# Two residual mixing layers: gated convolution and pooling, then memory and attention

A Trainium2 kernel in raw Bass, and a series of changes to it. Each change is traced through the code, then its result is given.

The kernel walks 2048 tokens in `NB` = 4 blocks of 512, and each engine runs its own `Fori` over them. The sync queue loads `xin`, and 66 weight units per block into three stages, gpsimd splits each unit into `w_hi` and `w_lo` in two slots, and the PE multiplies high and low parts into eight PSUM banks. The scalar queue computes squares, copies and activations and stores the output rows, while the vector queue does the norms, gates, residual additions and the splits into `y_hi` and `y_lo`. Inside the block loops the order between engines rests on counting semaphores with thresholds built on block times a count per block: `s_unit` and `s_split` for weights, `s_yo` for the split output of the odd layer, `s_fin` for its final additions, `s_store` for the stores.

## The inputs

The reference program's inputs, by name, type and shape:

~~~text
x: float32 [1, 2048, 1024]
even_norm: float32 [1, 1024]
even_w_in: float32 [1, 1024, 3072]
even_conv_w: float32 [1, 3, 512]
even_pool_w: float32 [1, 4, 128, 128]
even_pool_scale: float32 [1, 512]
even_w_out: float32 [1, 1024, 1024]
odd_norm: float32 [1, 1024]
odd_w_in: float32 [1, 1024, 3336]
odd_i_bias: float32 [1, 4]
odd_f_bias: float32 [1, 4]
odd_sinks: float32 [1, 8]
odd_w_out: float32 [1, 1024, 1024]
final_norm: float32 [1024]
~~~

## The kernel

This version passes the check below. Parts that the changes do not touch are left out, as marked.

~~~python
from contextlib import ExitStack
import concourse.bass as bass
from concourse import mybir
F32 = mybir.dt.float32
F32R = mybir.dt.float32r
I32 = mybir.dt.int32
ALU = mybir.AluOpType
ACT = mybir.ActivationFunctionType
AX = mybir.AxisListType
P = 128
D = 1024
S = 2048
TB = 512
NB = S // TB
TT = TB // P
KT = D // P
HALF = D // 2
CONV = 512
GROUPS = 4
HEADS, KVH, HD = 8, 2, 64
MH, MD, ME = 4, 64, 128
EPS = 1e-6
MASKED = -1e30
QSCALE = 0.125
RSQRT_MAGIC = float(0x5F3759DF)
E_XA, E_BG, E_CG, E_GA, E_U, E_GB = (CONV * i for i in range(6))
O_CQ, O_CK, O_CV, O_GC, O_DQ, O_DK, O_DV, O_DI, O_DO = 0, 512, 640, 768, 1280, 1536, 1792, 2304, 2312
O_GD = O_DO + 512
U_CONV, U_POOL, U_EOUT = 0, 16, 24
U_DK, U_DV, U_DQ, U_CK, U_CV, U_CQ, U_DOGD, U_GC, U_OOUT = 32, 34, 38, 40, 41, 42, 46, 54, 58
UNITS = 66
STAGES, SLOTS = 3, 2
OOUT_ORDER = (2, 3, 0, 1)
PIECES = 2 * TT
POOL_SETUP = 69
CONSTS = 10
DVE_STEPS = 319
def trunk(nc, x, even_norm, even_w_in, even_conv_w, even_pool_w, even_pool_scale, even_w_out,
# ... lines 39 to 41 left out
    rows_dram = nc.dram_tensor("gate_rows", [MH, 3, TB], F32, kind="Internal").ap()
    def chan_unit(w, col):
        return [(slice(0, P), w[:, col:col + P].rearrange("(k p) c -> p k c", p=P), None)]
    def head_pair_unit(w, col, j):
        return [(slice(0, P), w[:, col + 256 * g + 64 * j:col + 256 * g + 64 * j + 64]
                 .rearrange("(k p) c -> p k c", p=P), g) for g in range(KVH)]
    def row_unit(w, row, col):
        return [(slice(0, P), w[row:row + 2 * P, col:col + 512].rearrange("(k p) c -> p k c", p=P), "rows")]
    def head_row_unit(w, kp, col):
        return [(slice(64 * g, 64 * g + 64),
                 w[256 * g + 128 * kp:256 * g + 128 * kp + 128, col:col + 512]
                 .rearrange("(k p) c -> p k c", p=64), "rows") for g in range(KVH)]
# ... lines 54 to 74 left out
    with ctx:
        def sb(name, shape, dt=F32):
            return ctx.enter_context(nc.sbuf_tensor(name, shape, dt))
        def sem(name):
            return ctx.enter_context(nc.semaphore(name))
# ... lines 80 to 96 left out
        PW = TB + 16
        conv_u = [proj[:, 5 * PW * i:5 * PW * i + 2 + TB] for i in range(2)]
        conv_y = [proj[:, 5 * PW * i + PW:5 * PW * i + PW + TB] for i in range(2)]
        conv_c = [proj[:, 5 * PW * i + 2 * PW:5 * PW * i + 2 * PW + TB] for i in range(2)]
        conv_t = [proj[:, 5 * PW * i + 3 * PW:5 * PW * i + 3 * PW + TB] for i in range(2)]
        conv_g = [proj[:, 5 * PW * i + 4 * PW:5 * PW * i + 4 * PW + TB] for i in range(2)]
        pool_u = [proj[:, 5 * PW * i:5 * PW * i + PW] for i in range(2)]
        pool_t = [proj[:, 5 * PW * i + PW:5 * PW * i + 2 * PW] for i in range(2)]
        pool_g = [proj[:, 5 * PW * i + 2 * PW:5 * PW * i + 3 * PW] for i in range(2)]
        pool_s = [proj[:, 5 * PW * i + 3 * PW:5 * PW * i + 4 * PW] for i in range(2)]
        pool_d = [proj[:, 5 * PW * i + 4 * PW:5 * PW * i + 5 * PW] for i in range(2)]
        pool_diff = [(pool_s, pool_d)[(g + 1) % 2][g % 2] for g in range(GROUPS)]
        work = sb("work", [P, 8 * TB])
        xs = [work[:, D * i:D * i + D] for i in range(2)]
# ... lines 111 to 158 left out
        bank = [ctx.enter_context(nc.psum_tensor(f"bank{i}", [P, 512], F32)) for i in range(2)]
        pair_a = ctx.enter_context(nc.psum_tensor("pair_a", [P, 2, 512], F32))
        pair_b = ctx.enter_context(nc.psum_tensor("pair_b", [P, 2, 512], F32))
        pair_c = ctx.enter_context(nc.psum_tensor("pair_c", [P, 2, 512], F32))
# ... lines 163 to 171 left out
        s_vset = sem("vec_setup")
        s_sq = sem("squares")
        s_xs = sem("scaled")
        s_xt = sem("transposed")
# ... lines 176 to 182 left out
        s_pool_t = sem("pool_t")
        s_pool_diff = sem("pool_diff")
        s_pool_gate = sem("pool_gate")
        s_gates_tok = sem("gates_tok")
# ... lines 187 to 215 left out
        s_ye = sem("y_even_ready")
        s_yo = sem("y_odd_ready")
        s_pm = sem("pool_product")
        s_res = sem("res_ready")
        s_fin = sem("fin_ready")
        s_norm = sem("out_normed")
        s_store = [sem(f"stored{i}") for i in range(TT)]
        s_gmm = sem("gates_product")
        s_grow = sem("gates_rows")
        s_rowst = sem("rows_stored")
        s_bc = [sem(f"rows_bc{i}") for i in range(2)]
        s_cvt = sem("values_transposed")
        s_ma = sem("mem_scores")
        s_mb = sem("mem_products")
        s_aa = sem("att_scores")
        s_ab = sem("att_transposed")
        s_ac = sem("att_values")
        block = ctx.enter_context(nc.Block())
        def wait_unit(eng, b, u):
            eng.wait_ge(s_unit, b * UNITS + u + 1 + SLOTS)
        @block.sync
        def _(sp):
            def load_unit(i):
                for parts, src, kind in units[i]:
                    dst = stage[i % STAGES]
                    if kind == "rows":
                        d = dst[parts, :].rearrange("p (k c) -> p k c", k=2)
                    else:
                        d = dst[parts, :].rearrange("p (k c) -> p k c", k=KT)
                        if kind is not None:
                            d = d[:, :, 64 * kind:64 * kind + 64]
                    sp.dma_start(d, src).then_inc(s_staged[i % STAGES], 16)
            x_rows = x[0]
            with sp.Fori(0, NB) as b:
                sp.wait_ge(s_yo, b * 8 + 1)
                for tt in range(TT):
                    sp.dma_start(xin[:, tt, :], x_rows[bass.ds(b * TB + tt * P, P), :]).then_inc(s_x[tt], 16)
                for i in range(UNITS):
                    sp.wait_ge(s_split, b * UNITS + i + 1)
                    load_unit(i)
                    if i in (U_CK, U_CK + 3, U_CK + 5):
                        for c in {U_CK: (0, 1), U_CK + 3: (2,), U_CK + 5: (3,)}[i]:
                            if c == 0:
                                sp.wait_ge(s_rowst, b * 32 + 32)
                            if c >= 2:
                                sp.wait_ge(s_mem_end, b * 4 + c - 1)
                            r = rows_dram[:, :, c * P:(c + 1) * P]
                            sp.dma_start(row_bc[c % 2], r[:, 2, :].partition_broadcast(P)).then_inc(s_bc[c % 2], 16)
                            sp.dma_start(emt_bc[c % 2], r[:, 1, :].partition_broadcast(P)).then_inc(s_bc[c % 2], 16)
                            for g in range(2):
                                sp.dma_start(inter_bc[c % 2][64 * g:64 * g + 64],
                                             r[g:MH:2, 0, :].partition_broadcast(64)).then_inc(s_bc[c % 2], 16)
        @block.gpsimd
        def _(pool):
            g = nc.gpsimd
            n = [0]
            def step(ins):
                n[0] += 1
                ins.then_inc(s_pool, 1)
                pool.wait_ge(s_pool, n[0])
            step(g.memset(ident[:, :], 0.0))
            step(g.affine_select(out=ident[:, :], in_=ident[:, :], compare_op=ALU.not_equal, fill=1.0,
                                 base=0, pattern=[[-1, P]], channel_multiplier=1))
            step(g.memset(causal[:, :], 0.0))
            step(g.affine_select(out=causal[:, :], in_=causal[:, :], compare_op=ALU.is_ge, fill=MASKED,
                                 base=0, pattern=[[1, P]], channel_multiplier=-1))
            step(g.memset(ones[:, :], 1.0))
            step(g.iota(junk[:, 0:2 * P], pattern=[[-1, 2 * P]], base=P, channel_multiplier=1,
                        allow_small_or_imprecise_dtypes=True))
            for h in range(HEADS):
                step(g.tensor_scalar(bias[:, h, :], junk[:, 0:2 * P], -2.0 ** (-8.0 * (h + 1) / HEADS), 0.0,
                                     ALU.mult, ALU.add))
                step(g.affine_select(out=bias[:, h, :], in_=bias[:, h, :], compare_op=ALU.is_ge, fill=MASKED,
                                     base=P, pattern=[[-1, 2 * P]], channel_multiplier=1))
                step(g.affine_select(out=bias[:, h, :], in_=bias[:, h, :], compare_op=ALU.is_gt, fill=MASKED,
                                     base=0, pattern=[[1, 2 * P]], channel_multiplier=-1))
            for t in (q_plain[:, :, :], q_inter[:, :, :], k_att[:, :], v_att[:, :, :], state[:, :, :], conv_hist[:, :, :], pool_hist[:, :, :],
                      carry_m[:, :], carry_b[:, :]):
                step(g.memset(t, 0.0))
            step(g.memset(first[:, :], MASKED))
            step(g.memset(chunk_mask[:, :], 1.0))
            step(g.memset(chunk_mask[:, 0:TB:P], 0.0))
            step(g.memset(corr[:, :, :], 1.0))
            for k in range(GROUPS):
                w = 2 << k
                for t in range(w - 1):
                    step(g.memset(corr[:, k, t:t + 1], w / (t + 1.0)))
            assert n[0] == POOL_SETUP, n[0]
            pool.wait_ge(s_const, 16 * CONSTS)
            g.tensor_scalar(wg_hi[:, :, :], wg_raw[:, :, :], 1.0, 0.0, ALU.mult, ALU.add).then_inc(s_pool, 1)
            pool.wait_ge(s_pool, POOL_SETUP + 1)
            g.tensor_tensor(wg_lo[:, :, :], wg_raw[:, :, :], wg_hi[:, :, :].bitcast(F32), ALU.subtract).then_inc(s_pool, 1)
            pool.wait_ge(s_pool, POOL_SETUP + 2)
            g.sem_inc(s_split, STAGES)
            with pool.Fori(0, NB) as b:
                for i in range(UNITS):
                    sg, sl = i % STAGES, i % SLOTS
                    pool.wait_ge(s_staged[sg], b * stage_total[sg] + stage_upto[i])
                    pool.wait_ge(s_unit, b * UNITS + i + 1)
                    g.sem_inc(s_slot)
                    g.tensor_scalar(w_hi[sl][:, :], stage[sg][:, :], 1.0, 0.0, ALU.mult, ALU.add).then_inc(s_whi, 1)
                    pool.wait_ge(s_whi, b * UNITS + i + 1)
                    g.tensor_tensor(w_lo[sl][:, :], stage[sg][:, :], w_hi[sl][:, :].bitcast(F32),
                                    ALU.subtract).then_inc(s_split, 1)
        @block.tensor
        def _(pe):
            t = nc.tensor
            def mm3(dst, l_hi, l_lo, r_hi, r_lo, start, stop):
                t.matmul(dst, l_hi, r_hi, start=start, stop=False)
                t.matmul(dst, l_hi, r_lo, start=False, stop=False)
                return t.matmul(dst, l_lo, r_hi, start=False, stop=stop)
            pe.wait_ge(s_pool, POOL_SETUP + 2)
            pe.wait_ge(s_const, 16 * CONSTS)
            pe.sem_inc(s_unit, SLOTS)
            with pe.Fori(0, NB) as b:
                def chan(u, dst):
                    pe.wait_ge(s_split, b * UNITS + u + 1 + STAGES)
                    sl = u % SLOTS
                    for k in range(KT):
                        last = mm3(dst, w_hi[sl][:, k * P:(k + 1) * P], w_lo[sl][:, k * P:(k + 1) * P],
                                   h_hi[:, k, :], h_lo[:, k, :], k == 0, k == KT - 1)
                    last.then_inc(s_unit, 1)
                def token(u, kp, src_hi, src_lo, base, start, stop):
                    pe.wait_ge(s_split, b * UNITS + u + 1 + STAGES)
                    sl = u % SLOTS
                    for kk in range(2):
                        k = 2 * kp + kk
                        for tt in range(TT):
                            a = slice(tt * P, (tt + 1) * P)
                            c = slice(512 * kk, 512 * kk + 512)
                            last = mm3(banks[base + tt], src_hi[:, k, a], src_lo[:, k, a],
                                       w_hi[sl][:, c], w_lo[sl][:, c], start and kk == 0, stop and kk == 1)
                    last.then_inc(s_unit, 1)
                def norm_transposes(ph):
                    for tt in range(TT):
                        pe.wait_ge(s_xs, b * 8 + 4 * ph + tt + 1)
                        for hb in range(2):
                            if tt >= 2:
                                pe.wait_ge(s_hlo, b * 16 + 8 * ph + 2 * (tt - 2) + hb + 1)
                            for q in range(4):
                                k = 4 * hb + q
                                last = t.transpose(banks[2 * (tt % 2) + hb][:, q * P:(q + 1) * P],
                                                   xs[tt % 2][:, k * P:(k + 1) * P], ident[:, :])
                            last.then_inc(s_xt, 1)
                norm_transposes(0)
                pe.wait_ge(s_hlo, b * 16 + 8)
                for c in range(4):
                    for j in range(4):
                        if c >= 2 and j == 0:
                            pe.wait_ge(s_ye, b * 8 + c - 1)
                        chan(U_CONV + 4 * c + j, banks[4 * (c % 2) + j])
                def pool_product(g):
                    pe.wait_ge(s_pool_diff, b * 4 + g + 1)
                    t.matmul(banks[4 + g], pool_w[:, g, :], pool_diff[g][:, 16:PW], start=True, stop=True
                             ).then_inc(s_pm, 1)
                for g in range(GROUPS):
                    if g == 0:
                        pe.wait_ge(s_ye, b * 8 + 3)
                    if g >= 2:
                        pe.wait_ge(s_pool_gate, b * 4 + g - 1)
                    for j in range(2):
                        chan(U_POOL + 2 * g + j, banks[2 * (g % 2) + j])
                    if g == 1:
                        pe.wait_ge(s_ye, b * 8 + 4)
                    if g >= 1:
                        pool_product(g - 1)
                pe.wait_ge(s_pool_gate, b * 4 + 4)
                for n in range(2):
                    for kp in range(4):
                        if n == 0 and kp == 2:
                            pool_product(3)
                            pe.wait_ge(s_ye, b * 8 + 8)
                        token(U_EOUT + 4 * n + kp, kp, y_hi, y_lo, 4 * n, kp == 0, kp == 3)
# ... lines 389 to 474 left out
                def att_a(p):
                    sbk, g = p // 2, p % 2
                    r = slice(64 * g, 64 * g + 64)
                    if p:
                        pe.wait_ge(s_att_added, b * 8 + p)
                    else:
                        pe.wait_ge(s_mem_end, b * 4 + 4)
                    for j in range(4):
                        last = t.matmul(pair_b[:, j // 2, 256 * (j % 2):256 * (j % 2) + 256],
                                        q_att[r, j, sbk * P:(sbk + 1) * P], k_att[r, sbk * P:(sbk + 2) * P],
                                        start=True, stop=True)
                    last.then_inc(s_aa, 1)
                def att_b(p):
                    pe.wait_ge(s_att_normed, b * 8 + p + 1)
                    if p:
                        pe.wait_ge(s_att_pa, b * 8 + p)
                        pe.wait_ge(s_att_pv, b * 8 + p)
                    for kb in range(2):
                        for j in range(4):
                            last = t.transpose(pair_c[:, kb, j * P:(j + 1) * P],
                                               scores[:, 4 * (p % 2) + j, kb * P:(kb + 1) * P], ident[:, :])
                    last.then_inc(s_ab, 1)
                def att_c(p):
                    sbk, g = p // 2, p % 2
                    pe.wait_ge(s_att_pa, b * 8 + p + 1)
                    pe.wait_ge(s_att_pv, b * 8 + p + 1)
                    if sbk >= 2 and g == 0:
                        pe.wait_ge(s_att_out, b * 4 + sbk - 1)
                    elif g == 0 and sbk == 1:
                        pe.wait_ge(s_mem_state, b * 4 + 4)
                    for kb in range(2):
                        last = t.matmul(banks[2 + sbk % 2][64 * g:64 * g + 64, :],
                                        v_att[:, sbk + kb, 64 * g:64 * g + 64], probs_t[:, p % 2, kb, :],
                                        start=(kb == 0), stop=(kb == 1))
                    last.then_inc(s_ac, 1)
                for s in range(12):
                    if 2 <= s < PIECES + 2:
                        att_b(s - 2)
                    if 3 <= s < PIECES + 3:
                        att_c(s - 3)
                    if s < PIECES:
                        att_a(s)
                    if s in (2, 4, 6, 8):
                        pe.wait_ge(s_gate_t, b * 12 + s - 1)
                    elif s > 1:
                        pe.wait_ge(s_gated, b * 8 + (s - 1) // 2 if s < 10 else b * 8 + s - 5)
                    chan(U_DOGD + s, banks[s % 2])
                for n in range(2):
                    for i, kp in enumerate(OOUT_ORDER):
                        if n == 0 and i == 0:
                            pe.wait_ge(s_yo, b * 8 + 4 + 1)
                            pe.wait_ge(s_gated, b * 8 + 8)
                            pe.wait_ge(s_att_out, b * 4 + 4)
                        if n == 0 and i == 2:
                            pe.wait_ge(s_yo, b * 8 + 8 + 1)
                        token(U_OOUT + 4 * n + i, kp, y_hi, y_lo, 4 * n, i == 0, i == 3)
        @block.scalar
        def _(act):
            a = nc.scalar
            for dst, src in (
                    (gains[0][:, :], even_norm[0].partition_broadcast(P)),
                    (gains[1][:, :], odd_norm[0].partition_broadcast(P)),
                    (gains[2][:, :], final_norm.partition_broadcast(P)),
                    (pool_w[:, :, :], even_pool_w[0].rearrange("g c d -> c g d")),
                    (conv_w[:, :, :], even_conv_w[0].rearrange("k (c p) -> p k c", p=P)),
                    (pool_sc[:, :], even_pool_scale[0].rearrange("(g p) -> p g", p=P)),
                    (neg_sink[:, :], odd_sinks[0].partition_broadcast(P)),
                    (wg_raw[:, :, :], ow[:, O_DI:O_DI + 2 * MH].rearrange("(k p) c -> p k c", p=P)),
                    (ib[:, :], odd_i_bias[0].rearrange("(h o) -> h o", o=1)),
                    (fb[:, :], odd_f_bias[0].rearrange("(h o) -> h o", o=1))):
                act.dma_start(dst, src, allow_slow_non_contiguous=True).then_inc(s_const, 16)
            act.wait_ge(s_const, 16 * CONSTS)
            act.wait_ge(s_pool, POOL_SETUP)
            out_rows = out[0]
            for tt in range(TT):
                act.sem_inc(s_store[tt], 1)
            with act.Fori(0, NB) as b:
                squares = [0]
                def square(ph, src, tt, hf):
                    if squares[0]:
                        act.wait_ge(s_sq, b * 24 + squares[0])
                    squares[0] += 1
                    a.activation(junk[:, :], src[:, tt, hf * HALF:(hf + 1) * HALF], ACT.Square,
                                 accum_out=sums[:, ph, tt, hf:hf + 1]).then_inc(s_sq, 1)
                def evacuate(ph, tt):
                    for hb in range(2):
                        act.wait_ge(s_xt, b * 16 + 8 * ph + 2 * tt + hb + 1)
                        a.activation(h_hi[:, 4 * hb:4 * hb + 4, tt * P:(tt + 1) * P],
                                     banks[2 * (tt % 2) + hb].rearrange("p (k t) -> p k t", k=4),
                                     ACT.Copy).then_inc(s_hhi, 1)
                for tt in range(TT):
                    act.wait_ge(s_x[tt], b * 16 + 16)
                    square(0, xin, tt, 0)
                    square(0, xin, tt, 1)
                    if tt:
                        evacuate(0, tt - 1)
                evacuate(0, TT - 1)
                for c in range(4):
                    wait_unit(act, b, U_CONV + 4 * c)
                    if c >= 2:
                        act.wait_ge(s_ye, b * 8 + c - 1)
                    a.activation(conv_c[c % 2], banks[4 * (c % 2)], ACT.Copy).then_inc(s_conv_c, 1)
                    wait_unit(act, b, U_CONV + 4 * c + 3)
                    a.activation(conv_t[c % 2], banks[4 * (c % 2) + 3], ACT.Tanh, scale=0.5).then_inc(s_conv_t, 1)
                for g in range(GROUPS):
                    wait_unit(act, b, U_POOL + 2 * g)
                    act.wait_ge(s_ye, b * 8 + 3 + g)
                    a.activation(pool_u[g % 2][:, 16:PW], banks[2 * (g % 2)], ACT.Copy).then_inc(s_pool_u, 1)
                    wait_unit(act, b, U_POOL + 2 * g + 1)
                    a.activation(pool_t[g % 2][:, 0:TB], banks[2 * (g % 2) + 1], ACT.Tanh,
# ... lines 585 to 618 left out
                def mem_q(c):
                    if c:
                        act.wait_ge(s_ma, b * 4 + c)
                    else:
                        act.wait_ge(s_q_mem, b * 2 + 2)
                    for g in range(2):
                        last = a.activation(q_plain[64 * g:64 * g + 64, g:MH:2, :],
                                            q_mem[64 * g:64 * g + 64, :, c * P:(c + 1) * P], ACT.Copy)
                    last.then_inc(s_q_plain, 1)
                def mem_exp(c):
                    act.wait_ge(s_mem_masked, b * 4 + c + 1)
                    if c:
                        act.wait_ge(s_mb, b * 4 + c)
                    for h in range(MH):
                        last = a.activation(decay_w[:, h, :], row_bc[c % 2][:, h, :], ACT.Exp,
                                            bias=cols[:, c % 2, h:h + 1])
                    last.then_inc(s_mem_exp, 1)
                    if c < TT - 1:
                        mem_q(c + 1)
                def mem_abs(c):
                    act.wait_ge(s_mb, b * 4 + c + 1)
                    a.activation(recip[:, :, :], banks[7].rearrange("p (h t) -> p h t", h=MH),
                                 ACT.Abs).then_inc(s_mem_abs, 1)
                def att_query(j):
                    wait_unit(act, b, U_CQ + j)
                    a.activation(q_att[:, j, :], banks[j % 2], ACT.Copy, scale=QSCALE).then_inc(s_q_att, 1)
# ... lines 645 to 667 left out
                def att_exp(p):
                    q = p % 2
                    act.wait_ge(s_att_max, b * 8 + p + 1)
                    for j in range(4):
                        a.activation(scores[:, 4 * q + j, :], scores[:, 4 * q + j, :], ACT.Exp,
                                     bias=sm[:, q, 4 + j:5 + j], accum_out=sm[:, q, 8 + j:9 + j])
                    a.activation(sm[:, q, 12:16], sm[:, q, 16:20], ACT.Exp).then_inc(s_att_exp, 1)
                for s in range(12):
                    if s < PIECES:
                        att_exp(s)
                    if 2 <= s < PIECES + 2:
                        p = s - 2
                        act.wait_ge(s_ab, b * 8 + p + 1)
                        if p >= 2:
                            act.wait_ge(s_ac, b * 8 + p - 1)
                        a.activation(probs_t[:, p % 2, 0, :], pair_c[:, 0, :], ACT.Copy).then_inc(s_att_pa, 1)
                    if s >= 4 and s % 2 == 0 and s <= 10:
                        sbk = (s - 4) // 2
                        act.wait_ge(s_ac, b * 8 + 2 * sbk + 2)
                        a.activation(mixed[:, 0:4, sbk * P:(sbk + 1) * P],
                                     banks[2 + sbk % 2].rearrange("p (j t) -> p j t", j=4),
                                     ACT.Copy).then_inc(s_att_out, 1)
                    wait_unit(act, b, U_DOGD + s)
                    if s >= 2:
                        act.wait_ge(s_gated, b * 8 + (s // 2 if s < 9 else s - 5))
                    a.activation(gate_tanh[s % 2], banks[s % 2], ACT.Tanh, scale=0.5).then_inc(s_gate_t, 1)
                for tt in range(TT):
                    act.wait_ge(s_fin, b * 8 + tt + 1)
                    square(2, res, tt, 0)
                for tt in range(TT):
                    act.wait_ge(s_fin, b * 8 + 4 + tt + 1)
                    square(2, res, tt, 1)
                for tt in range(TT):
                    act.wait_ge(s_norm, b * 4 + tt + 1)
                    act.dma_start(out_rows[bass.ds(b * TB + tt * P, P), :], res[:, tt, :]).then_inc(s_store[tt], 16)
            for tt in range(TT):
                act.wait_ge(s_store[tt], 16 * NB + 1)
        @block.vector
        def _(dve):
            v = nc.vector
            dve.wait_ge(s_const, 16 * CONSTS)
            dve.wait_ge(s_pool, POOL_SETUP)
            v.tensor_scalar(pool_sc[:, :], pool_sc[:, :], 0.5, None, ALU.mult).then_inc(s_vset, 1)
            v.tensor_scalar(neg_sink[:, :], neg_sink[:, :], -1.0, None, ALU.mult).then_inc(s_vset, 1)
            dve.sem_inc(s_yo, 1)
            dve.wait_ge(s_vset, 2)
            with dve.Fori(0, NB) as b:
                count = [0]
                def step(ins):
                    ins.then_inc(s_dve, 1)
                    count[0] += 1
                def sync():
                    dve.wait_ge(s_dve, b * DVE_STEPS + count[0])
                def link(ins):
                    step(ins)
                    sync()
                def rsqrt(ph, tt):
                    m, t, y = rs[:, tt, 0:1], rs[:, tt, 1:2], rs[:, tt, 2:3]
                    link(v.tensor_tensor(m, sums[:, ph, tt, 0:1], sums[:, ph, tt, 1:2], ALU.add))
                    link(v.tensor_scalar(m, m, 1.0 / D, EPS, ALU.mult, ALU.add))
                    link(v.tensor_scalar(t.bitcast(I32), m.bitcast(I32), 1, None, ALU.logical_shift_right))
                    link(v.tensor_scalar(y.bitcast(I32), t.bitcast(I32), -1.0, RSQRT_MAGIC, ALU.mult, ALU.add))
                    for _ in range(3):
                        link(v.scalar_tensor_tensor(t, y, m, y, ALU.mult, ALU.mult))
                        link(v.tensor_scalar(t, t, -0.5, 1.5, ALU.mult, ALU.add))
                        link(v.tensor_tensor(y, y, t, ALU.mult))
                    return y
                def split_h(ph, tt):
                    for hb in range(2):
                        dve.wait_ge(s_hhi, b * 16 + 8 * ph + 2 * tt + hb + 1)
                        a = slice(4 * hb, 4 * hb + 4), slice(tt * P, (tt + 1) * P)
                        v.tensor_tensor(h_lo[:, a[0], a[1]], banks[2 * (tt % 2) + hb].rearrange("p (k t) -> p k t", k=4),
                                        h_hi[:, a[0], a[1]].bitcast(F32), ALU.subtract).then_inc(s_hlo, 1)
                def norm(ph, src):
                    for tt in range(TT):
                        dve.wait_ge(s_sq, b * 24 + 8 * ph + (2 * tt + 2 if ph == 0 else 5 + tt))
                        y = rsqrt(ph, tt)
                        if tt >= 2:
                            dve.wait_ge(s_xt, b * 16 + 8 * ph + 2 * (tt - 2) + 2)
                        v.scalar_tensor_tensor(xs[tt % 2], src[:, tt, :], y, gains[ph][:, :],
                                               ALU.mult, ALU.mult).then_inc(s_xs, 1)
                        if tt:
                            split_h(ph, tt - 1)
                    split_h(ph, TT - 1)
                def split_y(k, full, signal):
                    link(v.tensor_copy(y_hi[:, k, :], full))
                    v.tensor_tensor(y_lo[:, k, :], full, y_hi[:, k, :].bitcast(F32), ALU.subtract).then_inc(signal, 1)
# ... lines 755 to 758 left out
                    step(v.tensor_copy(u[:, 0:2], conv_hist[:, c, :]))
                    dve.wait_ge(s_conv_c, b * 4 + c + 1)
                    wait_unit(dve, b, U_CONV + 4 * c + 1)
                    link(v.tensor_tensor(u[:, 2:2 + TB], conv_c[q], banks[bk + 1], ALU.mult))
                    step(v.tensor_copy(conv_hist[:, c, :], u[:, TB:TB + 2]))
                    link(v.tensor_scalar(y, u[:, 0:TB], conv_w[:, 0, c:c + 1], None, ALU.mult))
                    for k in (1, 2):
                        link(v.scalar_tensor_tensor(y, u[:, k:k + TB], conv_w[:, k, c:c + 1], y, ALU.mult, ALU.add))
                    wait_unit(dve, b, U_CONV + 4 * c + 2)
                    step(v.tensor_tensor(y, y, banks[bk + 2], ALU.mult))
                    dve.wait_ge(s_conv_t, b * 4 + c + 1)
                    link(v.scalar_tensor_tensor(conv_g[q], conv_t[q], 1.0, banks[bk + 3], ALU.add, ALU.mult))
                    link(v.scalar_tensor_tensor(y, y, 0.5, conv_g[q], ALU.mult, ALU.mult))
                    split_y(c, y, s_ye)
                def pool_pre(g):
                    q, w = g % 2, 2 << g
                    u, bufs = pool_u[q], (pool_s[q], pool_d[q])
                    step(v.tensor_copy(u[:, 0:16], pool_hist[:, g, :]))
                    dve.wait_ge(s_pool_u, b * 4 + g + 1)
                    sync()
                    step(v.tensor_copy(pool_hist[:, g, :], u[:, TB:TB + 16]))
                    src, off = u, 1
                    for level in range(g + 1):
                        dst = bufs[level % 2]
                        lo = 2 * off - 1
                        link(v.tensor_tensor(dst[:, lo:PW], src[:, lo:PW], src[:, lo - off:PW - off], ALU.add))
                        src, off = dst, 2 * off
                    link(v.tensor_tensor(src[:, 16:32], src[:, 16:32], corr[:, g, :], ALU.mult))
                    v.scalar_tensor_tensor(pool_diff[g][:, 16:PW], src[:, 16:PW], 1.0 / w, u[:, 16:PW],
                                           ALU.mult, ALU.subtract).then_inc(s_pool_diff, 1)
                    dve.wait_ge(s_pool_t, b * 4 + g + 1)
                    v.scalar_tensor_tensor(pool_g[q][:, 0:TB], pool_t[q][:, 0:TB], 1.0, banks[2 * q + 1],
                                           ALU.add, ALU.mult).then_inc(s_pool_gate, 1)
                def pool_end(g):
                    q = g % 2
                    dve.wait_ge(s_pm, b * 4 + g + 1)
                    dve.wait_ge(s_pool_gate, b * 4 + g + 1)
                    y = pool_t[q][:, 0:TB]
                    link(v.scalar_tensor_tensor(y, banks[4 + g], pool_sc[:, g:g + 1], pool_g[q][:, 0:TB],
                                                ALU.mult, ALU.mult))
                    split_y(4 + g, y, s_ye)
                pool_pre(0)
                for g in range(1, GROUPS):
                    pool_pre(g)
                    pool_end(g - 1)
                pool_end(GROUPS - 1)
                for n in range(2):
                    wait_unit(dve, b, U_EOUT + 4 * n + 3)
                    for tt in range(TT):
                        if n == 0:
                            dve.wait_ge(s_store[tt], b * 16 + 1)
                        c = slice(n * 512, n * 512 + 512)
                        v.tensor_tensor(res[:, tt, c], banks[4 * n + tt], xin[:, tt, c], ALU.add).then_inc(s_res, 1)
                norm(1, res)
                dve.wait_ge(s_grow, b + 1)
                step(v.tensor_scalar(row_u[:, :], banks[2][0:MH, :], ib[:, :], None, ALU.add))
                dve.wait_ge(s_row_abs, b + 1)
                step(v.tensor_scalar(row_m[:, :], banks[3][0:MH, :], fb[:, :], 0.0, ALU.add, ALU.min))
                dve.wait_ge(s_row_ln, b + 1)
                sync()
                link(v.tensor_tensor(row_m[:, :], row_m[:, :], row_t[:, :], ALU.subtract))
                step(v.tensor_tensor_scan(row_c[:, :], chunk_mask[:, :], row_m[:, :], 0.0, ALU.mult, ALU.add))
                link(v.memset(row_t[:, :], 0.0))
                step(v.tensor_tensor(row_u[:, :], row_u[:, :], row_c[:, :], ALU.subtract))
                step(v.tensor_copy(row_t[:, 0:1], carry_b[:, :]))
                step(v.tensor_tensor(m_prev[:, 0:1], carry_m[:, :], carry_b[:, :], ALU.add))
                link(v.tensor_copy(row_t[:, P:TB:P], row_c[:, P - 1:TB - 1:P]))
                link(v.tensor_tensor_scan(row_m[:, :], row_t[:, :], row_u[:, :], carry_m[:, :], ALU.add, ALU.max))
                step(v.tensor_tensor(m_prev[:, 1:TT], row_m[:, P - 1:TB - 1:P], row_c[:, P - 1:TB - 1:P], ALU.add))
                step(v.tensor_copy(carry_m[:, :], row_m[:, TB - 1:TB]))
                step(v.tensor_copy(carry_b[:, :], row_c[:, TB - 1:TB]))
                step(v.tensor_scalar(gate_rows[:, 3, :], row_m[:, :], -1.0, None, ALU.mult))
                link(v.scalar_tensor_tensor(gate_rows[:, 1, :], row_c[:, :], -1.0, row_m[:, :],
                                            ALU.mult, ALU.subtract))
                by_chunk = lambda r: r.rearrange("h (c t) -> h c t", c=TT)
                v.tensor_tensor(by_chunk(gate_rows[:, 2, :]), by_chunk(row_u[:, :]),
                                row_m[:, P - 1:TB:P].unsqueeze(2).broadcast_to([MH, TT, P]), ALU.subtract)
                v.tensor_tensor(by_chunk(gate_rows[:, 0, :]), by_chunk(gate_rows[:, 3, :]),
                                m_prev[:, :].unsqueeze(2).broadcast_to([MH, TT, P]), ALU.add).then_inc(s_rows_end, 1)
# ... lines 838 to 854 left out
                def mem_post(c):
                    q, a = c % 2, slice(c * P, (c + 1) * P)
                    dve.wait_ge(s_mb, b * 4 + c + 1)
                    for i in range(2):
                        last = v.scalar_tensor_tensor(state[:, i, :], state[:, i, :], inter_bc[q][:, i, P - 1:P],
                                                      banks[3][:, 256 * i:256 * i + 256], ALU.mult, ALU.add)
                    last.then_inc(s_mem_state, 1)
                    dve.wait_ge(s_mem_abs, b * 4 + c + 1)
                    link(v.tensor_tensor(recip, recip, emt_bc[q], ALU.max))
                    link(v.reciprocal(recip, recip))
                    v.tensor_tensor(mixed[:, 4:8, a], banks[6].rearrange("p (h t) -> p h t", h=MH), recip,
                                    ALU.mult).then_inc(s_mem_end, 1)
# ... lines 867 to 869 left out
                def att_add(p):
                    sbk, g, q = p // 2, p % 2, p % 2
                    dve.wait_ge(s_aa, b * 8 + p + 1)
                    if p >= 2:
                        dve.wait_ge(s_ab, b * 8 + p - 1)
                    sc, src = scores[:, 4 * q:4 * q + 4, :], pair_b[:, :, :].rearrange("p b (j k) -> p (b j) k", j=2)
                    bi = bias[:, 4 * g:4 * g + 4, :]
                    if sbk == 0:
                        v.scalar_tensor_tensor(sc[:, :, 0:P], src[:, :, 0:P], first[:, :], bi[:, :, 0:P], ALU.add, ALU.add)
                        v.tensor_tensor(sc[:, :, P:2 * P], src[:, :, P:2 * P], bi[:, :, P:2 * P],
                                        ALU.add).then_inc(s_att_added, 1)
                    else:
                        v.tensor_tensor(sc, src, bi, ALU.add).then_inc(s_att_added, 1)
                    dve.wait_ge(s_att_added, b * 8 + p + 1)
                    link(v.tensor_reduce(sm[:, q, 0:4], sc, AX.X, ALU.max))
# ... lines 885 to 888 left out
                def att_norm(p):
                    q = p % 2
                    dve.wait_ge(s_att_exp, b * 8 + p + 1)
                    link(v.tensor_tensor(sm[:, q, 20:24], sm[:, q, 8:12], sm[:, q, 12:16], ALU.add))
                    link(v.reciprocal(sm[:, q, 20:24], sm[:, q, 20:24]))
                    for j in range(4):
                        last = v.tensor_scalar(scores[:, 4 * q + j, :], scores[:, 4 * q + j, :],
                                               sm[:, q, 20 + j:21 + j], None, ALU.mult)
                    last.then_inc(s_att_normed, 1)
                for s in range(12):
# ... lines 899 to 908 left out
                    if s < 8 and s % 2 == 1:
# ... lines 910 to 914 left out
                        link(v.scalar_tensor_tensor(gate_a, gate_a, 0.25, gate_b, ALU.mult, ALU.mult))
                        split_y(4 + j, gate_a, s_yo)
                    if s >= 8:
                        dve.wait_ge(s_gate_t, b * 12 + s + 1)
# ... lines 919 to 922 left out
                for j in range(4):
                    g = att_gate[:, j, :]
                    link(v.scalar_tensor_tensor(g, mixed[:, j, :], 0.5, g, ALU.mult, ALU.mult))
                    split_y(j, g, s_yo)
                for n in range(2):
                    wait_unit(dve, b, U_OOUT + 4 * n + 3)
                    for tt in range(TT):
                        c = slice(n * 512, n * 512 + 512)
                        v.tensor_tensor(res[:, tt, c], banks[4 * n + tt], res[:, tt, c], ALU.add).then_inc(s_fin, 1)
                for tt in range(TT):
                    dve.wait_ge(s_sq, b * 24 + 16 + 5 + tt)
                    y = rsqrt(2, tt)
                    v.scalar_tensor_tensor(res[:, tt, :], res[:, tt, :], y, gains[2][:, :],
# ... lines 936 to 940 left out
_INS = ['x', 'even_norm', 'even_w_in', 'even_conv_w', 'even_pool_w', 'even_pool_scale', 'even_w_out',
        'odd_norm', 'odd_w_in', 'odd_i_bias', 'odd_f_bias', 'odd_sinks', 'odd_w_out', 'final_norm']
def kernel(**inputs):
# ... lines 944 to 948 left out
    for name in _INS:
        a = np.ascontiguousarray(inputs[name])
        arrays[f"in_{name}"] = a
        args.append(nc.dram_tensor(f"in_{name}", a.shape, mybir.dt.from_np(a.dtype), kind="ExternalInput").ap())
    args.append(nc.dram_tensor("result", (1, S, D), F32, kind="ExternalOutput").ap())
# ... lines 954 to 957 left out
~~~

## The check

Each version is built for the chip and then run in the instruction-level simulator with its race detector on. The run must end, and the outputs must be finite and agree with the reference within bounds. A version can fail by a data race (a PSUM bank conflict among them), a semaphore race, a deadlock, NaN or inf, wrong values, a read of memory that it has not written, or a refusal by the build. The simulator fills memory that was never written with NaN and refuses most reads of bytes that still belong to an earlier tile.

## Change 1, to the kernel above

~~~diff
--- before.py
+++ after.py
@@ -357,6 +357,7 @@
                                 last = t.transpose(banks[2 * (tt % 2) + hb][:, q * P:(q + 1) * P],
                                                    xs[tt % 2][:, k * P:(k + 1) * P], ident[:, :])
                             last.then_inc(s_xt, 1)
+                pe.wait_ge(s_fin, b * 8)
                 norm_transposes(0)
                 pe.wait_ge(s_hlo, b * 16 + 8)
                 for c in range(4):
@@ -522,11 +523,11 @@
                 for n in range(2):
                     for i, kp in enumerate(OOUT_ORDER):
                         if n == 0 and i == 0:
-                            pe.wait_ge(s_yo, b * 8 + 4 + 1)
+                            pe.wait_ge(s_yo, b * 8 + 4)
                             pe.wait_ge(s_gated, b * 8 + 8)
                             pe.wait_ge(s_att_out, b * 4 + 4)
                         if n == 0 and i == 2:
-                            pe.wait_ge(s_yo, b * 8 + 8 + 1)
+                            pe.wait_ge(s_yo, b * 8 + 8)
                         token(U_OOUT + 4 * n + i, kp, y_hi, y_lo, 4 * n, i == 0, i == 3)
         @block.scalar
         def _(act):
@@ -546,8 +547,6 @@
             act.wait_ge(s_const, 16 * CONSTS)
             act.wait_ge(s_pool, POOL_SETUP)
             out_rows = out[0]
-            for tt in range(TT):
-                act.sem_inc(s_store[tt], 1)
             with act.Fori(0, NB) as b:
                 squares = [0]
                 def square(ph, src, tt, hf):
@@ -806,7 +805,7 @@
                     wait_unit(dve, b, U_EOUT + 4 * n + 3)
                     for tt in range(TT):
                         if n == 0:
-                            dve.wait_ge(s_store[tt], b * 16 + 1)
+                            dve.wait_ge(s_store[tt], b * 16)
                         c = slice(n * 512, n * 512 + 512)
                         v.tensor_tensor(res[:, tt, c], banks[4 * n + tt], xin[:, tt, c], ALU.add).then_inc(s_res, 1)
                 norm(1, res)
~~~

The change makes the PE wait on `s_fin` before each block's first transposes, lowers its two `s_yo` thresholds by one, and drops the initial increment of `s_store` with the +1 in the vector wait on it. Two things are to be checked: whether every `s_store[tt]` reaches the count that the scalar queue's closing wait names, and whether the `s_yo` waits cover all `y_hi` and `y_lo` slices read by `token`.

Without `act.sem_inc(s_store[tt], 1)`, each `s_store[tt]` is raised by its output store alone: 16 in each of `NB` = 4 trips, 64 in all. The closing line is still `act.wait_ge(s_store[tt], 16 * NB + 1)`, which names 65. The scalar queue would stop there for good, but only after its whole block loop.

`s_yo` still gets `dve.sem_inc(s_yo, 1)` in setup, then one increment per `split_y`: four from `split_y(4 + j, gate_a, s_yo)`, then four from `split_y(j, g, s_yo)` with j = 0 to 3. In block 0 the PE's second count, 8, is 1 + 7, met once `y_lo` slice 2 is written. The `tensor_copy` into `y_hi[:, 3, :]` comes later on the vector queue.

By `OOUT_ORDER` the fourth `token` has `kp` = 1 and reads slices 2 and 3. After the `s_yo` wait it waits only on `s_split`, which gpsimd raises. Nothing puts the write of `y_hi` slice 3 before that read, a data race in block 0, ahead of the closing wait.

Verdict: it fails with a data race.

Result: the version failed with a data race.

~~~text
RaceCondition: Single-core race (core 0)
READ(y_hi) without proper synchronization with prior op WRITE(y_hi) which is DVE instruction #410, but this READ is only synchronized with DVE instructions through #408.
Prior Instruction I-5611 : DVE TensorCopy wait:S[dve_step]>=R[DVE_tmp_5608] out=[dt.float32r@y_hi_set+1536:[[4096, 128], [1, 512]]] in=[dt.float32@proj_set+5632:[[6144, 128], [1, 512]]]  update:S[dve_step]++1
Current Instruction I-3540 :  PE Matmult out=[dt.float32@bank0_set:[[512, 128], [1, 512]]] in=[dt.float32r@w_hi1_set+512:[[1024, 128], [1, 512]], dt.float32r@y_hi_set+1536:[[4096, 128], [1, 128]]] start_tensor_calc=False stop_tensor_calc=False tile_size=(128, 128) tile_position=(0, 0) 
~~~

## Change 2, to the kernel above

~~~diff
--- before.py
+++ after.py
@@ -247,7 +247,7 @@
                     sp.dma_start(d, src).then_inc(s_staged[i % STAGES], 16)
             x_rows = x[0]
             with sp.Fori(0, NB) as b:
-                sp.wait_ge(s_yo, b * 8 + 1)
+                sp.wait_ge(s_yo, b * 8)
                 for tt in range(TT):
                     sp.dma_start(xin[:, tt, :], x_rows[bass.ds(b * TB + tt * P, P), :]).then_inc(s_x[tt], 16)
                 for i in range(UNITS):
@@ -522,11 +522,11 @@
                 for n in range(2):
                     for i, kp in enumerate(OOUT_ORDER):
                         if n == 0 and i == 0:
-                            pe.wait_ge(s_yo, b * 8 + 4 + 1)
+                            pe.wait_ge(s_yo, b * 8 + 4)
                             pe.wait_ge(s_gated, b * 8 + 8)
                             pe.wait_ge(s_att_out, b * 4 + 4)
                         if n == 0 and i == 2:
-                            pe.wait_ge(s_yo, b * 8 + 8 + 1)
+                            pe.wait_ge(s_yo, b * 8 + 8)
                         token(U_OOUT + 4 * n + i, kp, y_hi, y_lo, 4 * n, i == 0, i == 3)
         @block.scalar
         def _(act):
@@ -546,13 +546,10 @@
             act.wait_ge(s_const, 16 * CONSTS)
             act.wait_ge(s_pool, POOL_SETUP)
             out_rows = out[0]
-            for tt in range(TT):
-                act.sem_inc(s_store[tt], 1)
             with act.Fori(0, NB) as b:
                 squares = [0]
                 def square(ph, src, tt, hf):
-                    if squares[0]:
-                        act.wait_ge(s_sq, b * 24 + squares[0])
+                    act.wait_ge(s_sq, b * 24 + squares[0])
                     squares[0] += 1
                     a.activation(junk[:, :], src[:, tt, hf * HALF:(hf + 1) * HALF], ACT.Square,
                                  accum_out=sums[:, ph, tt, hf:hf + 1]).then_inc(s_sq, 1)
@@ -701,7 +698,7 @@
                     act.wait_ge(s_norm, b * 4 + tt + 1)
                     act.dma_start(out_rows[bass.ds(b * TB + tt * P, P), :], res[:, tt, :]).then_inc(s_store[tt], 16)
             for tt in range(TT):
-                act.wait_ge(s_store[tt], 16 * NB + 1)
+                act.wait_ge(s_store[tt], 16 * NB)
         @block.vector
         def _(dve):
             v = nc.vector
@@ -709,7 +706,6 @@
             dve.wait_ge(s_pool, POOL_SETUP)
             v.tensor_scalar(pool_sc[:, :], pool_sc[:, :], 0.5, None, ALU.mult).then_inc(s_vset, 1)
             v.tensor_scalar(neg_sink[:, :], neg_sink[:, :], -1.0, None, ALU.mult).then_inc(s_vset, 1)
-            dve.sem_inc(s_yo, 1)
             dve.wait_ge(s_vset, 2)
             with dve.Fori(0, NB) as b:
                 count = [0]
@@ -806,7 +802,7 @@
                     wait_unit(dve, b, U_EOUT + 4 * n + 3)
                     for tt in range(TT):
                         if n == 0:
-                            dve.wait_ge(s_store[tt], b * 16 + 1)
+                            dve.wait_ge(s_store[tt], b * 16)
                         c = slice(n * 512, n * 512 + 512)
                         v.tensor_tensor(res[:, tt, c], banks[4 * n + tt], xin[:, tt, c], ALU.add).then_inc(s_res, 1)
                 norm(1, res)
~~~

The change removes the initial increments of `s_yo` and `s_store`, lowers the printed waits on both by one, and makes every `square` wait on `s_sq`. Two things are to be checked: whether each `s_yo` and `s_store` threshold still stands for the same finished `split_y` or store, and whether the first `square` of each block waits for a count that `s_sq` has reached by earlier squares alone.

Each block raises `s_yo` eight times: `split_y(4 + j, gate_a, s_yo)` at s = 1, 3, 5, 7, then `split_y(j, g, s_yo)` for j = 0 to 3. Counting from 0, `b * 8 + 4` means the first four are finished and `b * 8 + 8` all eight, the events that one more named when the count began at 1. The sync queue's `b * 8` is the last split of the previous block; in block 0 it passes at once, with no earlier read of `xin` to protect. `s_store[tt]` gains 16 per block, so `b * 16` means every earlier block's store has landed, and `16 * NB` = 64 is all four.

Each `square` raises `s_sq` once. The vector waits end phase 0 at 8, phase 1 at 8 + 5 + 3 = 16 and phase 2 at 16 + 5 + 3 = 24 within a block. The first `square` of block b has `squares[0]` = 0 and waits for `b * 24`: zero in block 0, afterwards the 24 squares of each earlier block, all ahead of it on the scalar queue.

Verdict: it passes the check.

Result: the version passed the check.

## Change 3, on top of change 2

~~~diff
--- before.py
+++ after.py
@@ -357,6 +357,7 @@
                                 last = t.transpose(banks[2 * (tt % 2) + hb][:, q * P:(q + 1) * P],
                                                    xs[tt % 2][:, k * P:(k + 1) * P], ident[:, :])
                             last.then_inc(s_xt, 1)
+                pe.wait_ge(s_fin, b * 8)
                 norm_transposes(0)
                 pe.wait_ge(s_hlo, b * 16 + 8)
                 for c in range(4):
@@ -780,7 +781,7 @@
                         link(v.tensor_tensor(dst[:, lo:PW], src[:, lo:PW], src[:, lo - off:PW - off], ALU.add))
                         src, off = dst, 2 * off
                     link(v.tensor_tensor(src[:, 16:32], src[:, 16:32], corr[:, g, :], ALU.mult))
-                    v.scalar_tensor_tensor(pool_diff[g][:, 16:PW], src[:, 16:PW], 1.0 / w, u[:, 16:PW],
+                    v.scalar_tensor_tensor(bufs[(g + 1) % 2][:, 16:PW], src[:, 16:PW], 1.0 / w, u[:, 16:PW],
                                            ALU.mult, ALU.subtract).then_inc(s_pool_diff, 1)
                     dve.wait_ge(s_pool_t, b * 4 + g + 1)
                     v.scalar_tensor_tensor(pool_g[q][:, 0:TB], pool_t[q][:, 0:TB], 1.0, banks[2 * q + 1],
~~~

The change adds a PE wait on `s_fin` before `norm_transposes(0)` and has `pool_pre` name its difference output through `bufs` instead of `pool_diff`. Two things are to be checked: whether `s_fin` reaches `b * 8` without any work the PE issues after that wait, and whether `bufs[(g + 1) % 2]` is, for every `g`, the buffer that `pool_product` reads and differs from the final `src`.

`s_fin` is raised by the vector queue's final additions into `res`, 2 × 4 = 8 per block. They stand behind `wait_unit(dve, b, U_OOUT + 4 * n + 3)`, which for n = 1 names b × 66 + 65 + 1 + 2 = b × 66 + 68. The PE starts `s_unit` at 2 and adds 66 per block, so its last `token` of block b brings exactly that count. That token is issued before the PE comes to the next block's `pe.wait_ge(s_fin, b * 8)`, and in block 0 the wait names 0. No increment hangs on PE work behind the wait.

In `pool_pre`, `bufs` is `(pool_s[q], pool_d[q])` with `q` = g % 2. For g = 0 to 3, `bufs[(g + 1) % 2]` is `pool_d[0]`, `pool_s[1]`, `pool_d[0]`, `pool_s[1]`. The list `pool_diff` picks the same four, and `pool_product` reads them at the same columns `16:PW`. The level loop ends at level g with `src` = `bufs[g % 2]`, the other buffer, at its own `PW` columns of `proj`. The difference therefore never overwrites its source.

Verdict: it passes the check.

Result: the version passed the check.

## Change 4, to the kernel above

This one passes the check and is taken as given; a later change starts from it.

~~~diff
--- before.py
+++ after.py
@@ -522,7 +522,7 @@
                 for n in range(2):
                     for i, kp in enumerate(OOUT_ORDER):
                         if n == 0 and i == 0:
-                            pe.wait_ge(s_yo, b * 8 + 4 + 1)
+                            pe.wait_ge(s_yo, b * 8 + 4)
                             pe.wait_ge(s_gated, b * 8 + 8)
                             pe.wait_ge(s_att_out, b * 4 + 4)
                         if n == 0 and i == 2:
~~~

## Change 5, on top of change 2

~~~diff
--- before.py
+++ after.py
@@ -357,6 +357,7 @@
                                 last = t.transpose(banks[2 * (tt % 2) + hb][:, q * P:(q + 1) * P],
                                                    xs[tt % 2][:, k * P:(k + 1) * P], ident[:, :])
                             last.then_inc(s_xt, 1)
+                pe.wait_ge(s_fin, b * 8)
                 norm_transposes(0)
                 pe.wait_ge(s_hlo, b * 16 + 8)
                 for c in range(4):
~~~

The change adds a PE wait for `s_fin` to reach `b * 8` at the top of each block, before `norm_transposes(0)`. Two things are to be checked: whether the vector queue can make all eight `s_fin` increments of a block without PE work placed after the wait, and whether the banks that `norm_transposes(0)` overwrites have been read by the previous block's final additions into `res`.

The eight `s_fin` increments of a block sit on the additions into `res` after `wait_unit(dve, b, U_OOUT + 4 * n + 3)`. The larger of those waits names b × 66 + 65 + 1 + 2 = b × 66 + 68, and the PE's `s_unit`, begun at 2, has that value after the 66th unit of block b. That unit's `token` needs `s_split`, which gpsimd raises from staged weights and from `s_unit` counts of earlier units. All the PE work that this needs lies in front of the next block's wait in the PE's program. In block 0 the wait names 0.

`norm_transposes(0)` writes `banks[2 * (tt % 2) + hb]`, indices 0 to 3. The final additions read `banks[4 * n + tt]`: 0 to 3 for n = 0 and 4 to 7 for n = 1. Each increment is attached to the addition itself, and the Trainium skill's PSUM page says that such updates fire on completion. At `b * 8` all eight additions of every earlier block are complete, so the first transpose finds banks 0 to 3 already read.

Verdict: it passes the check.

Result: the version passed the check.

## Change 6, on top of change 5

~~~diff
--- before.py
+++ after.py
@@ -707,6 +707,7 @@
             dve.wait_ge(s_pool, POOL_SETUP)
             v.tensor_scalar(pool_sc[:, :], pool_sc[:, :], 0.5, None, ALU.mult).then_inc(s_vset, 1)
             v.tensor_scalar(neg_sink[:, :], neg_sink[:, :], -1.0, None, ALU.mult).then_inc(s_vset, 1)
+            dve.sem_inc(s_yo, 1)
             dve.wait_ge(s_vset, 2)
             with dve.Fori(0, NB) as b:
                 count = [0]
~~~

The change adds one increment of `s_yo` to the vector queue's setup, before the block loop, and alters no wait. Two things are to be checked: whether the sync queue's `s_yo` wait keeps the `xin` loads behind the last reads of the previous block, and whether the PE's wait for `b * 8 + 8` passes only after `split_y` has written all of `y_hi` and `y_lo` slices 0 to 3.

The sync queue waits for `b * 8` before it loads `xin`. With one count from setup, that value is met for b ≥ 1 after 8b − 1 splits, so the previous block's `split_y` of slice 3 may be open. Among the readers of `xin` are the phase 0 squares, which the vector queue's phase 0 norm awaits through `s_sq`, that norm itself, and the additions into `res` after `U_EOUT`. All of these precede the block's odd-layer splits on the vector queue, which the Trainium skill's PSUM page calls strict FIFO. The loads stay behind these reads.

At the PE, `s_yo` enters block b at 8b + 1 and gains one per odd-layer `split_y`, slices 4 to 7 first, then 0, 1, 2, 3. `b * 8 + 8` is met with the seventh, when `y_lo` slice 2 is written. The copy into `y_hi[:, 3, :]` is a later vector instruction. The fourth `token`, `kp` = 1, reads slices 2 and 3 with only an `s_split` wait of its own, which gpsimd raises. That read of `y_hi` slice 3 has no order against its write, so it races.

Verdict: it fails with a data race.

Result: the version failed with a data race.

~~~text
RaceCondition: Single-core race (core 0)
READ(y_hi) without proper synchronization with prior op WRITE(y_hi) which is DVE instruction #410, but this READ is only synchronized with DVE instructions through #408.
Prior Instruction I-5610 : DVE TensorCopy wait:S[dve_step]>=R[DVE_tmp_5607] out=[dt.float32r@y_hi_set+1536:[[4096, 128], [1, 512]]] in=[dt.float32@proj_set+5632:[[6144, 128], [1, 512]]]  update:S[dve_step]++1
Current Instruction I-3538 :  PE Matmult out=[dt.float32@bank0_set:[[512, 128], [1, 512]]] in=[dt.float32r@w_hi1_set+512:[[1024, 128], [1, 512]], dt.float32r@y_hi_set+1536:[[4096, 128], [1, 128]]] start_tensor_calc=False stop_tensor_calc=False tile_size=(128, 128) tile_position=(0, 0) 
~~~

## Change 7, on top of change 4

~~~diff
--- before.py
+++ after.py
@@ -526,7 +526,7 @@
                             pe.wait_ge(s_gated, b * 8 + 8)
                             pe.wait_ge(s_att_out, b * 4 + 4)
                         if n == 0 and i == 2:
-                            pe.wait_ge(s_yo, b * 8 + 8 + 1)
+                            pe.wait_ge(s_yo, b * 8 + 8)
                         token(U_OOUT + 4 * n + i, kp, y_hi, y_lo, 4 * n, i == 0, i == 3)
         @block.scalar
         def _(act):
~~~

The change lowers by one the `s_yo` count that the PE awaits before the third output-projection `token`, with the initial increment of `s_yo` kept. Two things are to be checked: whether reaching `b * 8 + 8` means that the last `split_y` of the block has written its `y_lo` slice, and whether the earlier `s_yo` and `s_gated` waits cover slices 4 to 7 for the first two tokens.

`dve.sem_inc(s_yo, 1)` puts one count on the semaphore before the loop. A block then adds eight: four from `split_y(4 + j, gate_a, s_yo)`, four from `split_y(j, g, s_yo)` with j = 0 to 3. Entering block b the count is 8b + 1, so `b * 8 + 8` is met after seven splits, the seventh being slice 2. For j = 3 the vector queue still has the `scalar_tensor_tensor` on `att_gate`, the `tensor_copy` into `y_hi[:, 3, :]` and the subtraction into `y_lo`. The count covers none of the three.

The first two tokens take `kp` = 2 and 3, slices 4 to 7; the `s_yo` and `s_gated` waits in front of them stand as in the version it starts from. The third takes `kp` = 0, slices 0 and 1, the fifth and sixth splits. The fourth takes `kp` = 1 and reads slices 2 and 3 with one further wait, on `s_split`, which gpsimd raises for weights. Its matmuls on k = 3 can read `y_hi` slice 3 before the copy has written it: a data race.

Verdict: it fails with a data race.

Result: the version failed with a data race.

~~~text
RaceCondition: Single-core race (core 0)
READ(y_hi) without proper synchronization with prior op WRITE(y_hi) which is DVE instruction #410, but this READ is only synchronized with DVE instructions through #408.
Prior Instruction I-5614 : DVE TensorCopy wait:S[dve_step]>=R[DVE_tmp_5611] out=[dt.float32r@y_hi_set+1536:[[4096, 128], [1, 512]]] in=[dt.float32@proj_set+5632:[[6144, 128], [1, 512]]]  update:S[dve_step]++1
Current Instruction I-3539 :  PE Matmult out=[dt.float32@bank0_set:[[512, 128], [1, 512]]] in=[dt.float32r@w_hi1_set+512:[[1024, 128], [1, 512]], dt.float32r@y_hi_set+1536:[[4096, 128], [1, 128]]] start_tensor_calc=False stop_tensor_calc=False tile_size=(128, 128) tile_position=(0, 0) 
~~~
